# A change to a kernel

A Trainium2 kernel in raw Bass. Each change is traced through the code before it is run; then its result is given, and at the end why.

## The inputs

From the reference program:

~~~python
D_MODEL = 2048
BATCH = 1
SEQ = 256
DEPTH = 1
D_RNN = 2048
N_RNN_BLOCKS = 8
RNN_BLOCK = D_RNN // N_RNN_BLOCKS
CONV_WIDTH = 4
LRU_C = 8.0
N_Q_HEADS = 32
N_KV_HEADS = 4
HEAD_DIM = 64
Q_GROUP = N_Q_HEADS // N_KV_HEADS
WINDOW = 128
ATTN_BLOCK = 128
ROPE_THETA = 10000.0
D_FF = 4 * D_MODEL
RMS_EPS = 1e-6
NEG_INF = -1e30
IN_SPLITS = (D_RNN, D_RNN, N_Q_HEADS * HEAD_DIM, N_KV_HEADS * HEAD_DIM, N_KV_HEADS * HEAD_DIM, D_MODEL, D_MODEL)
IN_OFFSETS = tuple(int(o) for o in np.cumsum(IN_SPLITS)[:-1])
D_IN = int(sum(IN_SPLITS))
Q_CHUNK = 128
A_CONFIGS = ((128, 1), (512, 4), (2048, 16))
N_A_GROUPS = len(A_CONFIGS)
A_HEADS_PER_GROUP = 4
A_HEADS = N_A_GROUPS * A_HEADS_PER_GROUP
A_BLOCK = 128
B_HEADS = 8
MOBA_BLOCK = 256
MOBA_TOPK = 3
C_KV_HEADS = 3
C_GROUP = 4
C_HEADS = C_KV_HEADS * C_GROUP
CMP_STRIDE = 16
CMP_LEN = 2 * CMP_STRIDE
CMP_HIDDEN = 128
SLC_BLOCK = 64
SLC_TOPN = 16
WIN = 512
FORCE_SCORE = 1e9
N_HEADS = A_HEADS + B_HEADS + C_HEADS
def setup_inputs(seed=0):
    out = dict(first_inputs(seed))
    for name, value in second_inputs(seed + 1).items():
        if name != "x":
            out[name + "_2"] = value
    return out
def setup_inputs(seed=0):
    import zlib
    import numpy as np
    out = dict(_drawn_inputs(seed))
    spreads = {}
    factors = {'b_rg_a': 8.0,
     'b_rg_x': 8.0,
     'attn_sinks': 3.353,
     'norm_attn_2': 4.933,
     'conv_b_2': 6.184,
     'norm_mlp_2': 5.65}
    for name, (base, spread) in spreads.items():
        noise = np.random.default_rng([zlib.crc32(name.encode()), seed]).standard_normal(out[name].shape)
        drawn = base * np.exp(spread * noise) if base else spread * noise
        out[name] = __import__('jax').numpy.asarray(drawn.astype(out[name].dtype))
    for name, factor in factors.items():
        out[name] = (out[name] * factor).astype(out[name].dtype)
    return out
~~~

## The kernel

This version passes the check below. Parts that the changes do not touch are left out, as marked.

~~~python
from contextlib import ExitStack
import concourse.bass as bass
import numpy as np
from concourse import mybir
F32 = mybir.dt.float32
F32R = mybir.dt.float32r
I32 = mybir.dt.int32
ALU = mybir.AluOpType
ACT = mybir.ActivationFunctionType
AX = mybir.AxisListType
P = 128
S = 256
# ... lines 13 to 26 left out
DN2_SUB = FF2_H // 2
# ... lines 28 to 32 left out
STREAM = [("X", 16, 16), ("RG", 4, 16), ("Q", 18, 16), ("Y", 16, 16), ("V", 2, 16), ("G", 32, 16),
# ... lines 34 to 37 left out
          ("FU0", 44, 16), ("FD0", 32, DN2_SUB), ("FU1", 44, 16), ("FD1", 32, DN2_SUB)]
U0, N_UNITS, T0 = {}, 0, {}
_t = 0
for _name, _n, _ in STREAM:
    U0[_name], T0[_name] = N_UNITS, _t
    N_UNITS += _n
    _t += {"RG": 0, "OC": NC_D, "OA": NC_D, "OB": NC_D}.get(_name, _n // 2 if _name[:2] in ("DN", "FD") else _n)
# ... lines 45 to 54 left out
class Link:
    def __init__(self, eng, sem):
        self.eng, self.sem, self.base, self.i, self.per, self.k = eng, sem, 0, 0, 0, 0
    def begin(self, i, per):
        self.i, self.per, self.k = i, per, 0
    def end(self, trips):
        assert self.k == self.per, f"{self.k} links in the loop"
        self.base, self.i, self.per, self.k = self.base + trips * self.per, 0, 0, 0
    def flush(self):
        self.base, self.k = self.base + self.k, 0
    def mark(self, ins):
        self.k += 1
        ins.then_inc(self.sem, 1)
        return self.base + self.i * self.per + self.k
# ... lines 69 to 84 left out
def program(nc, dram):
    with ExitStack() as ctx:
# ... lines 87 to 204 left out
        hi_ready = sem("hi_ready")
        lo_ready = sem("lo_ready")
        half_done = sem("half_done")
# ... lines 208 to 275 left out
        u_ready = sem("u_ready")
# ... lines 277 to 506 left out
        def _(pe):
# ... lines 508 to 617 left out
            def product(name, n, rhs, mid=None, peel=False, subs=SUB, ready=None, norm=None, first=0, wide=True, joint=0, behind=None, bank=0):
                n0, n1 = split_sizes(subs)
                def pair(i, fresh=False):
                    for s in range(2):
                        u = U0[name] + 2 * i + s
                        follow = ready if isinstance(i, int) and s == 0 else None
# ... lines 624 to 636 left out
                elif peel or ready:
                    pair(0)
                with pe.Fori(2 if bank else 1 if peel or ready else first, n // 2) as i:
                    pair(i)
            def product2(name, n, rhs, ready, subs=SUB):
                n0, n1 = split_sizes(subs)
                def pair(i):
                    for s in range(2):
                        pe.wait_ge(acc_free, T0[name] + 2 * i + s + 1)
                        for part in range(2):
                            u = U0[name] + 4 * i + 2 * s + part
                            follow = ready if isinstance(i, int) and s == 0 else None
# ... lines 649 to 714 left out
            with pe.Fori(0, 2) as bh:
                pe.wait_ge(xr_lo, 8 * bh + 8)
                for hx in range(4):
                    s, hf = hx // 2, hx % 2
                    u = U0["RG"] + 2 * bh + s
                    pe.wait_ge(lo_ready, 4 + 2 * u + hf + 1)
                    pe.wait_ge(rg_evac, 4 * bh + hx + 1)
# ... lines 722 to 737 left out
            def rotate_mid(i, s):
                if not (isinstance(i, int) and s == 0):
                    rotate(2 * i + s - 1, 1 - s)
            product("Q", 18, h2, mid=rotate_mid, peel=True)
# ... lines 742 to 774 left out
            for gp in range(2):
                def tile_units(i):
                    tile = 8 * gp + i
                    for e in range(2):
                        u = U0["G"] + 2 * tile + e
                        first = gp == 0 and isinstance(i, int)
# ... lines 781 to 787 left out
                        if e == 0 and not isinstance(i, int):
# ... lines 789 to 808 left out
            for hx in range(2):
                if hx == 0:
# ... lines 811 to 813 left out
                product2(f"DN{hx}", 16, u2, (u_ready, 2 + FF1_H * hx))
# ... lines 815 to 1023 left out
            for hx in range(2):
                product(f"FU{hx}", 44, f2, ready=None if hx else (h_ready, 4 + 2 * NC_D),
                        norm=None if hx else 5)
                product2(f"FD{hx}", 16, u2, (u_ready, 2 + 2 * FF1_H + FF2_H * hx), subs=DN2_SUB)
            sum_features(6)
        names = [n for n, _, _ in STREAM]
        subs_of = {n: k for n, _, k in STREAM}
        pairs_of = {n: k // 2 for n, k, _ in STREAM}
        def next_subs(name):
            at = names.index(name) + 1
            return subs_of[names[at]] if at < len(names) else 0
        def run_pairs(eng, name, trips, body, peel=False, link=None, per=0):
            lo = 0
            odd_end = next_subs(name) != subs_of[name]
            def one(i, n):
                if link:
                    link.begin(i, per)
                body(i, n)
            if peel:
                one(0, subs_of[name])
                lo = 1
            with eng.Fori(lo, trips - 1 if odd_end else trips) as i:
                one(i, subs_of[name])
            if odd_end:
                one(trips - 1, next_subs(name))
            if link:
                link.end(trips)
        @block.scalar
        def _(act):
# ... lines 1053 to 1070 left out
            def next_hi(pair, s, subs, hf=None):
                at = (pair, 1) if s == 0 else (pair + 1, 0)
                for k in (0, 1) if hf is None else (hf,):
                    if subs:
                        half_hi(*at, k, subs)
# ... lines 1076 to 1237 left out
            def body(i, n):
                for s in range(2):
                    c = 2 * i + s
                    first = isinstance(i, int)
# ... lines 1242 to 1249 left out
            run_pairs(act, "Y", 8, body, peel=True)
# ... lines 1251 to 1275 left out
            for gp in range(2):
                def body(i):
# ... lines 1278 to 1280 left out
                    if gp or not isinstance(i, int):
# ... lines 1282 to 1301 left out
            run_pairs(act, "MR", 8, body)
# ... lines 1303 to 1311 left out
            run_pairs(act, "MA", 8, body)
# ... lines 1313 to 1344 left out
            for hx in range(2):
# ... lines 1346 to 1348 left out
                def body(i, n):
                    for s in range(2):
                        next_hi(U0[f"UP{hx}"] // 2 + i, s, n)
                        hidden(2 * i + s, s)
                if hx == 0:
# ... lines 1354 to 1374 left out
                else:
                    run_pairs(act, "UP1", FF1_H // 2, body)
                n_u += FF1_H
                def body(i, n):
                    for s in range(2):
                        c, name = 2 * i + s, f"DN{hx}"
# ... lines 1381 to 1383 left out
                        if hx:
# ... lines 1385 to 1387 left out
                if hx == 0:
                    run_pairs(act, "DN0", 8, body)
# ... lines 1390 to 1492 left out
            def tile_c(t, more):
                for e in range(2):
                    pair = U0["A2"] // 2 + t
                    next_hi(pair, e, SUB, 0)
                    if e == 0 and not isinstance(t, int) or e == 0 and t:
# ... lines 1498 to 1510 left out
            for i in range(5):
                values("VAB", i, i % 2, 0, SUB if i < 4 else subs_of["OC"])
                if i >= 3:
                    exp_step(JOB_A, 0, i - 3, exp_a)
            for k in range(4):
                t, e, pair = k // 2, k % 2, U0["OC"] // 2 + k
                next_hi(pair, 0, subs_of["OC"], 0)
                act.wait_ge(t2_pair, k + 1)
                for g in range(2):
                    ins = act.activation(pt2[:, g, :], PS[:, 5 + g, 0:SC], ACT.Copy)
                ins.then_inc(pt2_pair, 1)
                next_hi(pair, 0, subs_of["OC"], 1)
                act.wait_ge(t2_ready, JOB_A + k + 1)
                act.activation(pt2[:, 2, :], PS[:, 5, 0:SC], ACT.Copy).then_inc(pt2_ready, 1)
                next_hi(pair, 1, subs_of["OA"], 0)
                if t == 0:
                    exp_step(JOB_A, 1, e, exp_a)
                else:
                    exp_step(JOB_B, 0, e, exp_b)
                next_hi(pair, 1, subs_of["OA"], 1)
                if e == 1:
                    act.wait_ge(o2_ready, 2 + JOB_A + k + 1)
                    for g in range(3):
                        out_hi(h_hi[:, 2 * g + t, :], 7 if g < 2 else 1, (g % 2) * S)
            def out_b(t):
                act.wait_ge(o2_ready, 2 + JOB_B + 2 * t + 2)
                out_hi(h_hi[:, 6 + t, :], 7, 0)
            def tile_b(t, more, n):
                for e in range(2):
                    pair = U0["OA"] // 2 + t
                    next_hi(pair, e, n if e else subs_of["OA"], 0)
                    if e == 0 and not isinstance(t, int) or e == 0 and t:
                        out_b(t - 1)
                    copy_step(JOB_B, t, e, copy_b)
                    next_hi(pair, e, n if e else subs_of["OA"], 1)
                    if more:
                        exp_step(JOB_B, t + 1, e, exp_b)
            tile_b(0, True, subs_of["OA"])
            with act.Fori(1, 3) as t:
                tile_b(t, True, subs_of["OA"])
            tile_b(3, False, next_subs("OA"))
            out_b(3)
            act.preload_act_table(ACT.Sqrt)
            def square_x(name, c, s):
                act.wait_ge(ss_step, n_sq[0] + c + 1)
                act.wait_ge(acc_free, 2 + T0[name] + c + 1)
                act.activation(tmp[s][:, 0:S], x[:, c, :], ACT.Square).then_inc(sq_ready, 1)
            for h in range(NC_D // 2 + 1):
                if h < NC_D // 2:
                    next_hi(U0["OB"] // 2 + h // 4, h // 2 % 2, SUB, h % 2)
                if h:
                    act.wait_ge(acc_free, 2 + T0["OB"] + 2 * h)
                    for c in (2 * h - 2, 2 * h - 1):
                        act.activation(f_hi[:, c, :], x[:, c, :], ACT.Identity, scale=pcol("norm_mlp_2", c)).then_inc(h_hi_ready, 1)
                    if h % 2 == 0:
                        own = slice(2 * h - 4, 2 * h)
                        act.activation(x_sq[:, own, :], x[:, own, :], ACT.Square).then_inc(sq_ready, 4)
            n_sq[0] += NC_D
            n_v = 0
            for hx in range(2):
                name = f"FU{hx}"
                def low_copy(i, s):
                    act.wait_ge(half_done, units_done(U0[name] + 2 * i + s))
                    act.wait_ge(acc_free, T0[name] + 2 * i + s + 1)
                    act.activation(low[:, s, :], PS[:, s, S:2 * S], ACT.Copy).then_inc(low_ready, 1)
                def silu(i):
                    act.wait_ge(av_ready, n_v + i + 1)
                    act.activation(tmp[5][:, 0:S], tmp[4][:, 0:S], ACT.Silu).then_inc(silu_ready, 1)
                def hidden_hi(i):
                    act.wait_ge(uv_ready, n_v + i + 1)
                    act.activation(u_hi[:, i, :], tmp[2][:, 0:S], ACT.Copy).then_inc(u_hi_ready, 1)
                def body(i, n):
                    first = isinstance(i, int) and i == 0
                    next_hi(U0[name] // 2 + i, 0, SUB)
                    if first and hx == 0:
                        deviation()
                        act.preload_act_table(ACT.Silu)
                    if not first:
                        silu(i - 1)
                    low_copy(i, 0)
                    next_hi(U0[name] // 2 + i, 1, n)
                    if not first:
# ... lines 1593 to 1598 stand in the diff
                if hx == 0:
# ... lines 1600 to 1614 stand in the diff
                                           scale=pcol("norm_final_2", 2 * i + s)).then_inc(out_scaled, 1)
                    run_pairs(act, "FD1", 8, body)
                    n_sq[0] += NC_D
            deviation()
        @block.vector
        def _(dve):
            link = Link(dve, dve_link)
            tt, ts, stt = dve.tensor_tensor, dve.tensor_scalar, dve.scalar_tensor_tensor
            dve.memset(ones[:], 1.0)
            dve.memset(eps[:], EPS)
            for credit, n in [(lo_ready, 4), (xr_ready, 2), (lru_pre, 2), (rope_done, 2), (yr_ready, 2), (s1_read, 2),
                              (o1_free, 1), (s2_read, 2), (o2_free, 1), (u_ready, 2), (h_ready, 4)]:
                dve.sem_inc(credit, n)
            link(dve.memset(tmp[0][:, 0:3], 0.0))
            link(dve.memset(tmp[1][:, 0:3], 0.0))
            dve.sem_inc(setup_done, 1)
            dve.wait_ge(par_landed, 16)
            lm = pcol("lru_lambda", 0, NC_D)
            link(ts(lam[:, 0, :], lm, -1.0, None, ALU.mult))
            tt(lam[:, 1, :], lam[:, 0, :], lm, ALU.min).then_inc(lam_exp_in, 1)
            def half_lo(pair, s, hf, subs):
                n0, n1 = split_sizes(subs)
                n, off = (n0, 0) if hf == 0 else (n1, n0)
                slot = 2 * s + hf
                dve.wait_ge(hi_ready, 4 * pair + 2 * s + hf + 1)
                tt(w_lo[:, slot, 0:n * P], w_raw[:, s, off * P:(off + n) * P],
                   w_hi[:, slot, 0:n * P].bitcast(F32), ALU.subtract).then_inc(lo_ready, 1)
            def next_lo(pair, s, subs, hf=None):
                at = (pair, 1) if s == 0 else (pair + 1, 0)
                for k in (0, 1) if hf is None else (hf,):
                    if subs:
                        half_lo(*at, k, subs)
            def merge(out, s):
                return dve.tensor_reduce(out, PS[:, s, :].rearrange("p (a b) -> p b a", a=2), AX.X, ALU.add)
            n_norm, n_h, n_b = [0], [0], [0]
            rstd = tmp[3][:, 0:S]
            def inverse_deviation(out=rstd):
                n_norm[0] += 1
                dve.wait_ge(std_ready, n_norm[0])
                link(dve.reciprocal(out, tmp[2][:, 0:S]))
                link.flush()
            rstd_twice = windows(tmp[3], 0, P, 0, [[0, 2], [1, S]])
            def normalise(gain, mid=None):
                inverse_deviation()
                bufs = [4, 0]
                def scaled(p, b):
                    dve.wait_ge(h_ready, n_h[0] + 2 * p + 2)
                    tt(windows(tmp[bufs[b]], 0, P, 0, [[264, 2], [1, S]]), x[:, bass.ds(2 * p, 2), :], rstd_twice, ALU.mult)\
                        .then_inc(hv_ready, 2)
                def lo(p, b):
                    for s in range(2):
                        c = 2 * p + s
                        dve.wait_ge(h_hi_ready, n_h[0] + c + 1)
                        stt(h_lo[:, c, :], tmp[bufs[b] + s][:, 0:S], pcol(gain, c), h_hi[:, c, :].bitcast(F32),
                            ALU.mult, ALU.subtract).then_inc(h_ready, 1)
                scaled(0, 0)
                scaled(1, 1)
                lo(0, 0)
                scaled(2, 0)
                lo(1, 1)
                if mid:
                    mid()
                with dve.Fori(1, 3) as i:
                    for b in range(2):
                        scaled(2 * i + b + 1, 1 - b)
                        lo(2 * i + b, b)
                scaled(7, 1)
                lo(6, 0)
                lo(7, 1)
                n_h[0] += NC_D
                dve.wait_ge(h_ready, 4 + n_h[0])
            def gain_lo(c, lo, hi, gain):
                dve.wait_ge(h_hi_ready, n_h[0] + c + 1)
                stt(lo[:, c, :], x[:, c, :], pcol(gain, c), hi[:, c, :].bitcast(F32), ALU.mult, ALU.subtract)\
                    .then_inc(h_ready, 1)
            def add_branch(next_gain=None):
                inverse_deviation()
                def scaled(p):
                    dve.wait_ge(gain_scaled, n_b[0] + 2 * p + 2)
                    own = bass.ds(2 * p, 2)
                    tt(qy[:, own, :], qy[:, own, :], rstd_twice, ALU.mult).then_inc(branch_scaled, 2)
                def add(p):
                    dve.wait_ge(branch_scaled, n_b[0] + 2 * p + 2)
                    own = bass.ds(2 * p, 2)
                    tt(x[:, own, :], x[:, own, :], qy[:, own, :], ALU.add).then_inc(x_new, 2)
# ... lines 1700 to 1764 left out
            def join_halves(c, s):
                dve.wait_ge(x_low, c + 1)
                pad = tmp[s][:, 3:3 + S]
                bank = s if not isinstance(c, int) or c > 1 else 2 + s
# ... lines 1769 to 1886 left out
            def body(i, more):
                for s in range(2):
# ... lines 1889 to 1894 left out
                    if more is False or not isinstance(i, int) or s:
# ... lines 1896 to 1937 left out
            def body(i, more):
                for s in range(2):
                    c, pair = 2 * i + s, U0["Y"] // 2 + i
                    first = more and isinstance(i, int)
# ... lines 1942 to 1995 left out
            for gp in range(2):
                def body(i):
# ... lines 1998 to 2006 left out
                    if isinstance(i, int):
                        dve.wait_ge(acc_free, 2 + T0["G"] + 16 * gp)
                    gate(0)
                    if gp or not isinstance(i, int):
# ... lines 2011 to 2039 left out
            run_pairs(dve, "MR", 8, body, link=link, per=2)
# ... lines 2041 to 2043 left out
            def body(i, n):
                for s in range(2):
                    c = 2 * i + s
                    if s == 0 and not isinstance(i, int):
# ... lines 2048 to 2051 left out
                    if not isinstance(i, int) or i + s:
# ... lines 2053 to 2055 left out
                    if not isinstance(i, int) or i + s:
# ... lines 2057 to 2059 left out
            run_pairs(dve, "MA", 8, body, peel=True, link=link, per=2)
# ... lines 2061 to 2091 left out
            for hx in range(2):
# ... lines 2093 to 2095 left out
                def merge_up(c, s, bank):
                    dve.wait_ge(half_done, units_done(U0[f"UP{hx}"] + c))
                    merge(tmp[s][:, 0:S], bank).then_inc(acc_free, 1)
                def relu_square(c, s):
                    dve.wait_ge(acc_free, 2 + T0[f"UP{hx}"] + c + 1)
                    stt(tmp[4 + s][:, 0:S], tmp[s][:, 0:S], 0.0, tmp[s][:, 0:S], ALU.max, ALU.mult).then_inc(relu_ready, 1)
                def unit(c, s):
                    merge_up(c, s, s)
                    if not isinstance(c, int) or c:
                        up_part(c - 1, 1 - s)
                    relu_square(c, s)
                def body(i, n):
                    for s in range(2):
                        next_lo(U0[f"UP{hx}"] // 2 + i, s, n)
# ... lines 2110 to 2113 left out
                if hx == 0:
# ... lines 2115 to 2146 left out
                else:
                    run_pairs(dve, "UP1", FF1_H // 2, body, peel=True)
                up_part(FF1_H - 1, 1)
                n_u += FF1_H
                def body(i, n):
                    for s in range(2):
                        c, name = 2 * i + s, f"DN{hx}"
# ... lines 2154 to 2157 left out
                        if hx:
# ... lines 2159 to 2163 left out
                if hx == 0:
                    run_pairs(dve, "DN0", 8, body)
# ... lines 2166 to 2182 left out
            def splits(name):
                def body(i, n):
                    for s in range(2):
                        next_lo(U0[name] // 2 + i, s, n if s else subs_of[name])
                run_pairs(dve, name, pairs_of[name], body)
# ... lines 2188 to 2288 left out
            def tile_c(t, more):
                for e in range(2):
                    normal_step(JOB_C, t, e, normal_c)
                    next_lo(U0["A2"] // 2 + t, e, SUB)
                    if e == 0 and not isinstance(t, int) or e == 0 and t:
# ... lines 2294 to 2335 left out
                     lambda e: maxima(e, lambda c: sb2[:, e, 0, c], AX.X))
            next_lo(U0["VAB"] // 2, 0, SUB)
            dve.wait_ge(acc_free, 2 + T0["VAB"])
            times_rstd(qk2[:, 0:12, :], 12).then_inc(qk_scaled, 1)
            next_lo(U0["VAB"] // 2, 1, SUB)
            times_rstd(qk2[:, 12:20, :], 8).then_inc(qk_scaled, 1)
            with dve.Fori(1, 3) as i:
                for s in range(2):
                    next_lo(U0["VAB"] // 2 + i, s, SUB)
            for e in range(2):
                soft_a(0, e)
                next_lo(U0["VAB"] // 2 + 3 + e, 0, SUB)
                next_lo(U0["VAB"] // 2 + 3 + e, 1, subs_of["OC"] if e else SUB)
            def join(name, c, bank):
                dve.wait_ge(half_done, 4 + 2 * U0[name] + c + 1)
                tt(x[:, c, :], PS[:, bank, 0:S], x[:, c, :], ALU.add).then_inc(acc_free, 1)
            for k in range(4):
                t, e, pair = k // 2, k % 2, U0["OC"] // 2 + k
                normal_step(JOB_A, t, e, normal_a)
                for f in range(4):
                    next_lo(pair, f // 2, subs_of["OA"], f % 2)
                    join("OC", 4 * k + f, 6 if f == 3 else 0)
                    if f == 1:
                        dve.wait_ge(t2_ready, JOB_A + k + 1)
                        (soft_b if t else soft_a)(0 if t else 1, e)
                if e == 1:
                    dve.wait_ge(o2_hi, 6 + 3 * (t + 1))
                    for g in range(3):
                        ins = out_lo(h_lo[:, 2 * g + t, :], h_hi[:, 2 * g + t, :], 7 if g < 2 else 1, (g % 2) * S)
                    ins.then_inc(o2_free, 1)
            link.flush()
            def out_b(t):
                dve.wait_ge(o2_hi, 12 + t + 1)
                out_lo(h_lo[:, 6 + t, :], h_hi[:, 6 + t, :], 7, 0).then_inc(o2_free, 1)
            def tile_b(t, more, n):
                for e in range(2):
                    pair = U0["OA"] // 2 + t
                    normal_step(JOB_B, t, e, normal_b)
                    next_lo(pair, e, n if e else subs_of["OA"], 0)
                    join("OA", 4 * t + 2 * e, 0)
                    if e == 0 and not isinstance(t, int) or e == 0 and t:
                        out_b(t - 1)
                    if more:
                        soft_b(t + 1, e)
                    next_lo(pair, e, n if e else subs_of["OA"], 1)
                    join("OA", 4 * t + 2 * e + 1, 4)
            tile_b(0, True, subs_of["OA"])
            link.flush()
            with dve.Fori(1, 3) as t:
                link.begin(t - 1, 2)
                tile_b(t, True, subs_of["OA"])
            link.end(2)
            tile_b(3, False, next_subs("OA"))
            out_b(3)
            link.flush()
            sq_base = 5 * NC_D
            def add_quarter(k, wait):
                link.wait(wait)
                dve.wait_ge(sq_ready, sq_base + 4 * k + 4)
                return link.mark(tt(x_sq[:, 0:4, :], x_sq[:, 0:4, :], x_sq[:, 4 * k:4 * k + 4, :], ALU.add))
            for h in range(NC_D // 2):
                next_lo(U0["OB"] // 2 + h // 4, h // 2 % 2, SUB, h % 2)
                dve.wait_ge(half_done, 4 + 2 * U0["OB"] + h + 1)
                own = slice(2 * h, 2 * h + 2)
                tt(x[:, own, :], PS[:, 2 * (h % 2):2 * (h % 2) + 2, 0:S], x[:, own, :], ALU.add).then_inc(acc_free, 2)
                for s in range(2):
                    if h:
                        gain_lo(2 * h - 2 + s, f_lo, f_hi, "norm_mlp_2")
                if h == 5:
                    dve.wait_ge(sq_ready, sq_base + 8)
                    added = link.mark(tt(x_sq[:, 0:4, :], x_sq[:, 0:4, :], x_sq[:, 4:8, :], ALU.add))
            for c in (NC_D - 2, NC_D - 1):
                gain_lo(c, f_lo, f_hi, "norm_mlp_2")
            n_h[0] += NC_D
            link.wait(add_quarter(3, add_quarter(2, added)))
            link(tt(x_sq[:, 0:2, :], x_sq[:, 0:2, :], x_sq[:, 2:4, :], ALU.add))
            link.flush()
            tt(sq_sum[:], x_sq[:, 0, :], x_sq[:, 1, :], ALU.add).then_inc(ss_step, NC_D)
            def join_x(name):
                def body(i, n):
# ... lines 2416 to 2427 stand in the diff
                def gated(i):
                    dve.wait_ge(silu_ready, n_v + i + 1)
                    tt(tmp[2][:, 0:S], tmp[5][:, 0:S], tmp[3][:, 0:S], ALU.mult).then_inc(uv_ready, 1)
                def hidden_lo(i):
                    dve.wait_ge(u_hi_ready, 2 * FF1_H + n_v + i + 1)
                    tt(u_lo[:, i, :], tmp[2][:, 0:S], u_hi[:, i, :].bitcast(F32), ALU.subtract).then_inc(u_ready, 1)
                def conv(i, s):
                    c = 44 * s + FF2_H * hx + i
                    v = tmp[3 + s][:, 0:S]
                    dve.wait_ge(low_ready, 18 + 2 * n_v + 2 * i + s + 1)
                    tt(tmp[s][:, 2:2 + S], PS[:, s, 0:S], low[:, s, :], ALU.add).then_inc(acc_free, 1)
                    dve.wait_ge(acc_free, 2 + T0[name] + 2 * i + s + 1)
                    link(tt(tmp[s][:, 2:2 + S], tmp[s][:, 2:2 + S], rstd2[:], ALU.mult))
                    link(ts(v, tmp[s][:, 2:2 + S], pcol("conv_w_2", 3 * c), pcol("conv_b_2", c), ALU.mult, ALU.add))
                    link(stt(v, tmp[s][:, 1:1 + S], pcol("conv_w_2", 3 * c + 1), v, ALU.mult, ALU.add))
                    return stt(v, tmp[s][:, 0:S], pcol("conv_w_2", 3 * c + 2), v, ALU.mult, ALU.add)
                def body(i, n):
                    first = isinstance(i, int) and i == 0
                    next_lo(U0[name] // 2 + i, 0, SUB)
                    if first and hx == 0:
                        inverse_deviation(rstd2[:])
                        link(dve.memset(tmp[0][:, 0:2], 0.0))
                        link(dve.memset(tmp[1][:, 0:2], 0.0))
                        link.flush()
                        link.begin(0, 6)
                    if not first:
                        gated(i - 1)
                        dve.wait_ge(uv_ready, n_v + i)
                    conv(i, 0)
                    next_lo(U0[name] // 2 + i, 1, n)
                    if not first:
# ... lines 2459 to 2465 stand in the diff
            inverse_deviation()
            dve.wait_ge(out_scaled, NC_D)
            for g in range(4):
                own = slice(4 * g, 4 * g + 4)
                tt(qy[:, own, :], qy[:, own, :], windows(tmp[3], 0, P, 0, [[0, 4], [1, S]]), ALU.mult).then_inc(x_new, 4)
def shape_constants():
    const = np.zeros((P, N_CONST), np.float32)
    const[:, C_ID:C_ID + P] = np.eye(P)
    for m in range(P):
        first = m % HD < HD // 2
        const[m + 32 if first else m - 32, C_ROT + m] = -1.0 if first else 1.0
    const[:, C_FREQ] = np.float32(10000.0) ** (-(2 * (np.arange(P) % (HD // 2))).astype(np.float32) / np.float32(HD))
    p, k = np.arange(P)[:, None], np.arange(S)[None, :]
    dist = np.concatenate([(p - k)[:, :P], p + P - k], 1)
    mask1 = np.where((dist >= 0) & (dist < 128), 0.0, NEG).astype(np.float32)
    ok = np.stack([16 * np.arange(N_CMP)[None, :] + CMP_LEN - 1 <= p + P * q for q in range(2)], 1)
    cmask = np.stack([np.where(ok, 0.0, NEG), ok], 1).astype(np.float32)
    return {"const": const, "mask1": mask1, "cmask": cmask}
def kernel(**inputs):
    import concourse.bacc as bacc
    from concourse.bass_utils import run_bass_kernel_spmd
    a = {k: np.asarray(v) for k, v in inputs.items()}
    def units(w, subs=SUB):
        k, n = w.shape
        t = w.reshape(k // P, P, n // P, P).transpose(2, 0, 1, 3)
        t = t.reshape(n // P, k // P // subs, subs, P, P).transpose(0, 1, 3, 2, 4)
        return np.ascontiguousarray(t).reshape(-1, P, subs * P)
    def units_v(w):
        t = w.reshape(2, HALF, P, -1, S).transpose(3, 0, 2, 1, 4)
        return np.ascontiguousarray(t).reshape(-1, P, HALF * S)
    def feature(v):
        v = v.reshape(-1, v.shape[-1] // P, P)
        return np.ascontiguousarray(v.transpose(2, 1, 0)).reshape(P, -1)
    arrays = shape_constants()
    arrays["xt"] = np.ascontiguousarray(a["x"][0].T.reshape(NC_D, P, S).transpose(1, 0, 2))
    arrays["pos"] = a["positions"][0]
    order = np.array([[8 * (2 * gp + e) + j for e in range(2)] for gp in range(2) for j in range(8)]).reshape(-1)
    q_cols = (order[:, None] * HD + np.arange(HD)[None, :]).reshape(-1)
    arrays["sinks"] = a["attn_sinks"][0][order]
    w = a["w_in"][0]
    o = np.cumsum([0, 2048, 2048, 2048, 256, 256, 2048, 2048])
    arrays["w_X"] = units(w[:, o[0]:o[1]])
    arrays["w_Q"] = np.concatenate([units(w[:, o[2]:o[3]][:, q_cols]), units(w[:, o[3]:o[4]])])
    arrays["w_Y"] = units(w[:, o[1]:o[2]])
    arrays["w_V"] = units_v(w[:, o[4]:o[5]])
    arrays["w_G"] = units(w[:, o[5]:o[7]])
    rg = np.stack([a["w_rg_a"][0], a["w_rg_x"][0]])
    rg = rg.reshape(2, 2, 4, 2, P, 2, P).transpose(1, 0, 4, 2, 5, 3, 6)
    arrays["w_RG"] = np.ascontiguousarray(rg).reshape(4, P, SUB * P)
    arrays["w_MR"] = units(a["w_rnn_proj"][0])
    arrays["w_MA"] = units(a["w_attn_proj"][0][q_cols])
    arrays["w_O"] = units(a["w_out"][0])
    up, down = a["w_mlp_up"][0], a["w_mlp_down"][0]
    for hx in range(2):
        arrays[f"w_UP{hx}"] = units(up[:, hx * FF1 // 2:(hx + 1) * FF1 // 2])
        arrays[f"w_DN{hx}"] = units(down[hx * FF1 // 2:(hx + 1) * FF1 // 2])
    w = a["w_in_2"][0]
    b0, c0 = 2304, 3840
    kv0 = c0 + 768
    branch = lambda i, kv: w[:, kv0 + 192 * i + HD * kv:kv0 + 192 * i + HD * (kv + 1)]
    cols = [w[:, c0:kv0]]
    cols += [branch(i, kv) for kv in range(KV_C) for i in (0, 1)]
    cols += [branch(i, kv) for kv in range(KV_C) for i in (2, 4)]
    arrays["w_C2"] = units(np.concatenate(cols, 1))
    cols = [branch(i, kv) for i in (3, 5) for kv in range(KV_C)]
    gate_cols = (np.arange(12)[:, None] * 3 + np.array([1, 2, 0])[None, :]).reshape(-1)
    cols += [w[:, kv0 + 1152:][:, gate_cols], np.zeros((D, P - 36), np.float32)]
    arrays["w_VC"] = units_v(np.concatenate(cols, 1))
    swapped = np.arange(256).reshape(2, 2, HD)[:, ::-1].reshape(-1)
    cols = [w[:, 768 * g + 256 * part:768 * g + 256 * (part + 1)][:, swapped if g == 1 else slice(None)]
            for g in range(3) for part in range(2)]
    arrays["w_A2"] = units(np.concatenate(cols, 1))
    arrays["w_B2"] = units(w[:, b0:b0 + 1024])
    cols = [w[:, 768 * g + 512:768 * g + 768] for g in range(3)] + [w[:, b0 + 1024:c0]]
    arrays["w_VAB"] = units_v(np.concatenate(cols, 1))
    w = a["w_out_2"][0]
    packed = lambda w, subs, n: np.ascontiguousarray(
        units(w, subs).reshape(-1, n, P, subs * P).transpose(0, 2, 1, 3)).reshape(-1, P, n * subs * P)
    arrays["w_OC"] = packed(w[20 * HD:], SUB_O, 2)
    arrays["w_OA"] = packed(np.concatenate([w[:256], w[256:512][swapped], w[512:768]]), SUB_O, 2)
# ... lines 2546 to 2548 left out
    for hx in range(2):
        arrays[f"w_FU{hx}"] = np.ascontiguousarray(both[:, hx].transpose(1, 0, 2, 3)).reshape(-1, P, SUB * P)
        arrays[f"w_FD{hx}"] = units(down[hx * FF2 // 2:(hx + 1) * FF2 // 2], DN2_SUB)
# ... lines 2552 to 2567 left out
~~~

## The check

Each version is built for the chip and then run in the instruction-level simulator with its race detector on. The run must end, and the outputs must be finite and agree with the reference within bounds. A version can fail by a data race, a semaphore race, a deadlock, NaN or inf, wrong values, a read of memory that it has not written, or a refusal by the build. The simulator fills memory that was never written with NaN and refuses most reads of bytes that still belong to an earlier tile. The race detector takes semaphore waits and drains, with what follows from them, as order. Queue order serves between TensorE's matmuls and transposes, except in the row-tile case below; on another engine it does not order a compute instruction's write after an earlier compute instruction's read, whatever the distance. It also counts as data races, when nothing orders them, two engines on one PSUM bank and 32-partition quadrant, reads included; two matmuls from different row tiles of one tiling mode into one bank and quadrant; and two Pool instructions in which different Q7 cores both read or both write the same 16 partitions, the cores being counted from each operand's start partition. A wait on an engine's compute instruction covers its earlier compute instructions. Most reads of SBUF or PSUM bytes last written under another tensor's name are refused, padding included.

## Change 1, to the kernel above

~~~diff
--- before.py
+++ after.py
@@ -1593,6 +1593,7 @@
                         hidden_hi(i - 1)
                     low_copy(i, 1)
                 run_pairs(act, name, FF2_H, body, peel=True)
+                next_hi(U0[f"FD{hx}"] // 2, 0, DN2_SUB)
                 silu(FF2_H - 1)
                 hidden_hi(FF2_H - 1)
                 n_v += FF2_H
@@ -1600,15 +1601,17 @@
                     def body(i, n):
                         for s in range(2):
                             pair = U0["FD0"] // 2 + 2 * i + s
-                            next_hi(pair, 0, DN2_SUB)
+                            if s or not isinstance(i, int) or i:
+                                next_hi(pair, 0, DN2_SUB)
                             next_hi(pair, 1, n if s else DN2_SUB)
-                    run_pairs(act, "FD0", 8, body)
+                    run_pairs(act, "FD0", 8, body, peel=True)
                 else:
                     act.preload_act_table(ACT.Sqrt)
                     def body(i, n):
                         for s in range(2):
                             pair = U0["FD1"] // 2 + 2 * i + s
-                            next_hi(pair, 0, DN2_SUB)
+                            if s or not isinstance(i, int) or i:
+                                next_hi(pair, 0, DN2_SUB)
                             next_hi(pair, 1, n if s else DN2_SUB)
                             square_x("FD1", 2 * i + s, s)
                             act.activation(qy[:, 2 * i + s, :], x[:, 2 * i + s, :], ACT.Identity,
@@ -2416,12 +2419,13 @@
                     for s in range(2):
                         c = 2 * i + s
                         pair = U0[name] // 2 + 2 * i + s
-                        next_lo(pair, 0, subs_of[name])
+                        if s or not isinstance(i, int) or i:
+                            next_lo(pair, 0, subs_of[name])
                         next_lo(pair, 1, n if s else subs_of[name])
                         dve.wait_ge(half_done, units_done(2 * pair + 1))
                         link(tt(x[:, c, :], PS[:, s, S:2 * S], x[:, c, :], ALU.add))
                         tt(x[:, c, :], PS[:, s, 0:S], x[:, c, :], ALU.add).then_inc(acc_free, 1)
-                run_pairs(dve, name, 8, body, link=link, per=2)
+                run_pairs(dve, name, 8, body, peel=True, link=link, per=2)
             n_v = 0
             for hx in range(2):
                 name = f"FU{hx}"
@@ -2459,7 +2463,9 @@
                         hidden_lo(i - 1)
                     conv(i, 1).then_inc(av_ready, 1)
                 run_pairs(dve, name, FF2_H, body, peel=True, link=link, per=6)
+                next_lo(U0[f"FD{hx}"] // 2, 0, DN2_SUB, 0)
                 gated(FF2_H - 1)
+                next_lo(U0[f"FD{hx}"] // 2, 0, DN2_SUB, 1)
                 hidden_lo(FF2_H - 1)
                 n_v += FF2_H
                 join_x(f"FD{hx}")
~~~

### Trace

1. The diff, hunk by hunk.
 - ACT, after `run_pairs(act, name, FF2_H, body, peel=True)` for FU: adds `next_hi(U0[f"FD{hx}"] // 2, 0, DN2_SUB)` before `silu(FF2_H - 1)`. It touches `w_hi` slots 2 and 3, `w_raw[:, 1]` and `hi_ready`.
 - ACT FD0 and FD1 bodies: the slot-0 call is skipped for literal `i == 0`, `s == 0`. FD0 gains `peel=True`.
 - DVE `join_x`: the same skip for `next_lo`, and `peel=True` with `link`, `per=2`.
 - DVE after FU: `next_lo(..., 0)` before `gated(FF2_H - 1)` and `next_lo(..., 1)` after it. They touch `w_lo` slots 2 and 3 and `lo_ready`.

2. Is `peel=True` missing for ACT FD1? The line `run_pairs(act, "FD1", 8, body)` stands unchanged, with no peel. In `run_pairs`, `lo = 0` then, and `eng.Fori(lo, trips - 1 if odd_end else trips)`. FD1 is the last name of `STREAM`, so `next_subs` gives 0, which differs from `DN2_SUB`, so `odd_end` holds. The loop is `Fori(0, 7)`, then `one(7, 0)`. The loop variable is not a Python int there, so in trip 0 `not isinstance(i, int)` is true and `next_hi(pair, 0, DN2_SUB)` still runs. The condition thus never suppresses the call in FD1 on ACT: for i = 7 it is an int, but nonzero.

3. What does ACT then do for hx = 1? It runs `next_hi(U0["FD1"] // 2, 0, 11)` after FU1 (FD subs are `DN2_SUB`, called p below with p = U0["FD1"] // 2), and then runs the same call again in trip 0 of the loop. `next_hi(p, 0, ..)` goes to `half_hi(p, 1, 0, ..)` and `half_hi(p, 1, 1, ..)`. So the two halves of unit U0["FD1"] + 1 are split twice. DVE, by contrast, has `peel=True` in `join_x` for both names, so it does `next_lo(p, 0)` once.

4. Consequence on `hi_ready`. DVE awaits `4 * pair + 2 * s + hf + 1`, a count of one per half in stream order, so each half_hi adds one (the body of `half_hi` is left out; the wait formula fixes this count). After the early call the count is 4p + 4, which is right for slots 2 and 3. The duplicate adds two more, to 4p + 6. DVE's `next_lo(p, 1)` goes to `half_lo(p + 1, 0, 0)` and waits 4(p+1) + 1 = 4p + 5, then 4p + 6. Those are met by the duplicates, before ACT has split pair p + 1, slot 0, halves 0 and 1.

5. Does a wait inside the duplicate stop ACT for ever? Its waits stand in left-out lines. They are a function of (pair, s, hf), and the first call has already passed them on rising counts, so `wait_ge` on the same values passes at once. If they take that form there is no hang. The link counters are not involved on ACT.

6. What the duplicate does to memory. It rewrites `w_hi` slots 2 and 3 from `w_raw[:, 1]`. Between the two calls ACT runs `silu(21)` and `hidden_hi(21)`. DVE's early `next_lo` reads `w_raw[:, 1]` and `w_hi` slots 2 and 3 on `hi_ready` ≥ 4p + 3 and 4p + 4, and increments `lo_ready`. With both halves done, two things may be under way: the stream load of the next unit for slot 1 into `w_raw[:, 1]`, and the PE matmuls of unit U0["FD1"] + 1, which read `w_hi` slots 2 and 3.

7. Is anything ordering the duplicate write against those reads? ACT reaches it after `hidden_hi(21)`, which waits `uv_ready` from `gated(21)`. DVE's half 0 comes before `gated`, and half 1 after it. The ACT write to slot 2 is ordered after DVE's half-0 read through `uv_ready`. For slot 3, half 1 is issued after `gated(21)`, whose increment is what releases ACT, so DVE's read of `w_hi` slot 3 and ACT's rewrite of it have no wait between them. The half's value wait on 4p + 4 is already met by the first call. That is a write and a read of the same bytes on two engines, unordered. The PE reads of slots 2 and 3 are likewise not awaited by the duplicate, since its waits name the previous occupant.

8. Also `w_raw[:, 1]`: once `lo_ready` has released it, the next load can land while the duplicate ACT copy reads it. That is a second unordered pair, and would put the weights of a later unit into `w_hi`.

9. And `half_lo(p + 1, 0, 0)`: released at 4p + 5 by the duplicate, it reads `w_hi` slot 0 and `w_raw[:, 0]` and writes `w_lo` slot 0 with no order against ACT's real split or against PE's reads of unit U0["FD1"]. The order it relied on ran through `hi_ready`.

10. The rest of the change, FD0. Peel on ACT gives `one(0)`, `Fori(1, 7)`, `one(7, 16)`; DVE does the same. The count of splits per unit is unchanged, and the early call follows `low_copy(21, 1)`, which waits `half_done` for FU unit 43, the last user of slot 1. `silu(21)` waits on `conv(21, 1)`, issued before DVE's early half, and DVE's `gated(21)` waits on `silu`, which sits behind only `next_hi`. No cycle.

11. Link under peel: `begin(0, 2)`, two marks, the loop on `base + i * 2`, the last trip i = 7, `end(8)` with k == 2. FU already combines peel, odd end and link.

12. Is the build touched? All operands are those of existing calls with integer pairs, so nothing new is refused.

13. Weighing. FD0 is sound. In FD1 ACT splits one unit twice and `hi_ready` runs two ahead. Wrong sums may follow and a stall at the tail is conceivable, but the unordered accesses to `w_hi` slots 2 and 3, `w_raw` and `w_lo` slot 0 come first and hold on any schedule, and the detector reports them. A semaphore race is less likely, as `hi_ready` has one incrementing engine. The forecast is a data race at the start of FD1.

Verdict before the run: it fails with a data race (chance of passing: 4 in 100).

### Result

The version failed with a data race.

~~~text
RaceCondition: Single-core race (core 0)
WRITE(w2_50) without proper synchronization with prior op READ(w2_50) which is PE instruction #15277, but this WRITE is only synchronized with PE instructions through #15254.
Prior Instruction I-8885 :  PE Matmult wait:S[u_ready]>=100 out=[dt.float32@PS_set:[[4096, 128], [1, 512]]] in=[dt.float32r@u2_59_set+5632:[[16384, 128], [1, 512]], dt.float32r@w2_50_set+4096:[[8192, 128], [1, 128]]] start_tensor_calc=False stop_tensor_calc=False tile_size=(128, 128) tile_position=(0, 0) 
Current Instruction I-11818 : ACT Activation wait:S[half_done]>=R[Activation_tmp_11815] out=[dt.float32r@w2_50_set+4096:[[8192, 128], [1, 768]]] in=[dt.float32@w_raw_49_set+2048:[[4096, 128], [1, 768]], 0, 1, 0] func=ActivationFunctionType.Copy  update:S[hi_ready]++1
~~~

## Trying a fix

Steps 3 and 7: the ACT write, `w2_50` +4096 from `w_raw_49` +2048, register-held wait, is trip 0's duplicate split of half 0; the PE read, `u_ready` >= 100 (2 + 64 + 22 + 12), is FD1's second unit. ACT's FD1 `run_pairs` needs the peel that step 2 finds missing.

~~~diff
--- before.py
+++ after.py
@@ -1617,5 +1617,5 @@
                             act.activation(qy[:, 2 * i + s, :], x[:, 2 * i + s, :], ACT.Identity,
                                            scale=pcol("norm_final_2", 2 * i + s)).then_inc(out_scaled, 1)
-                    run_pairs(act, "FD1", 8, body)
+                    run_pairs(act, "FD1", 8, body, peel=True)
                     n_sq[0] += NC_D
             deviation()
~~~

With the peel, trip 0 has the literal `i` 0, so the skip applies: each FD1 half is split once and `hi_ready` again matches the counts DVE awaits. ACT then does `one(0)`, `Fori(1, 7)` and `one(7, 0)`, as DVE does. `square_x` and the `qy` scaling keep their order and accept integers. The remaining risk is a fault at the early split itself that the duplicate hid, but FD0 has the same early split and was not reported. Chance of passing: 90 in 100.

The patched version passed the check.

The run confirms that the missing peel was the fault; the patched version was not run on a chip. The patch cures it and gives up nothing of the change: both early splits stay, and no wait is added. DVE's `join_x` and ACT's FD0 already peel, so no other printed place needs mending. The message prints no trip number, so trip 0 was an inference, and the 64 rests on `FF1_H`, whose line is left out.

## Why change 1 failed

The rule is the check's: a write on another engine needs order after an earlier read of the same bytes. Before the change each half was split once, and its `half_done` wait, in the left-out `half_hi`, likely covered the slot's earlier user; a repeat needs a wait on its own unit's readers.

A chip could be harmed too (not run): by the code `hi_ready` runs two ahead, so DVE's `half_lo` may subtract before ACT has written that half. Engines, the Trainium skill says, synchronise only through semaphores.

The trace in hindsight. The forecast of a data race was right. Steps 2 and 3 decided it and hold: the unpeeled FD1 loop makes the guard true in trip 0. Step 7 reached the reported pair, the PE reads that "are likewise not awaited by the duplicate", though it dwelt longer on DVE's slot 3 read, which the message does not name.

Steps 4 and 5 leaned on the left-out `half_hi`; the message shows one `hi_ready` increment and a `half_done` wait in a register. Step 8 rests on left-out loads and stays open. The second fault, `hi_ready` two ahead from step 4, had the same source and is gone from the patched version. Its pass also agrees with steps 10 and 11.

To carry over. When a change moves a first call ahead of a loop and guards the old one with `isinstance(i, int)`, check at each `run_pairs` call on each engine that the first trip is really peeled; otherwise the call runs twice and its counting semaphore runs ahead.
